# A change to a kernel

A Trainium2 kernel in raw Bass for eight cores. Each change is traced through the code before it is run; then its result is given, and at the end why.

## The inputs

From the reference program:

~~~python
D_MODEL = 2048
BATCH = 1
SEQ = 256
DEPTH = 1
NSA_HEADS = 16
NSA_KV_HEADS = 4
NSA_Q_PER_KV = NSA_HEADS // NSA_KV_HEADS
NSA_HEAD_DIM = 128
CMP_BLOCK = 32
CMP_STRIDE = 16
SLC_BLOCK = 64
SLC_TOP = 16
WINDOW = 512
Q_BLOCK = 128
ROPE_THETA = 500000.0
ROPE_DIM = NSA_HEAD_DIM // 4
SSM_D_INNER = D_MODEL
SSM_HEAD_DIM = 64
SSM_HEADS = SSM_D_INNER // SSM_HEAD_DIM
SSM_GROUPS = 4
SSM_HEADS_PER_GROUP = SSM_HEADS // SSM_GROUPS
SSM_STATE = 128
SSM_CONV = 4
SSM_CHUNK = 128
SSM_CONV_CH = SSM_D_INNER + 2 * SSM_GROUPS * SSM_STATE
PEER_HEADS = 8
PEER_N_KEYS = 128
PEER_N_EXPERTS = PEER_N_KEYS * PEER_N_KEYS
PEER_D_KEY = 256
PEER_TOPK = 16
TOKEN_BLOCK = 128
Q_COLS = NSA_HEADS * NSA_HEAD_DIM
KV_COLS = 3 * 2 * NSA_KV_HEADS * NSA_HEAD_DIM
NSA_GATE_COLS = 3 * NSA_HEADS
Z_COLS = SSM_D_INNER
XBC_COLS = SSM_CONV_CH
DT_COLS = SSM_HEADS
MERGE_COLS = 2 * D_MODEL
IN_SIZES = (Q_COLS, KV_COLS, NSA_GATE_COLS, Z_COLS, XBC_COLS, DT_COLS, MERGE_COLS)
EPS = 1e-6
~~~

The reference program's inputs, by name, type and shape, before any split over the cores:

~~~text
x: float32 [1, 256, 2048]
attn_norm: float32 [1, 2048]
w_in: float32 [1, 2048, 14416]
gate_bias: float32 [1, 2, 2048]
nsa_cmp_pos: float32 [1, 2, 32, 128]
nsa_cmp_w1: float32 [1, 2, 4096, 128]
nsa_cmp_b1: float32 [1, 2, 128]
nsa_cmp_w2: float32 [1, 2, 128, 128]
ssm_conv_w: float32 [1, 4, 3072]
ssm_conv_b: float32 [1, 3072]
ssm_dt_bias: float32 [1, 32]
ssm_a_log: float32 [1, 32]
ssm_d: float32 [1, 32]
ssm_norm: float32 [1, 2048]
w_branch_nsa: float32 [1, 2048, 2048]
w_branch_ssm: float32 [1, 2048, 2048]
w_out: float32 [1, 2048, 2048]
ffn_norm: float32 [1, 2048]
peer_w_q: float32 [1, 2048, 2048]
peer_sub_keys: float32 [1, 8, 2, 128, 128]
peer_u: float32 [1, 16384, 2048]
peer_v: float32 [1, 16384, 2048]
final_norm: float32 [2048]
~~~

## The kernel

This version passes the check below. Parts that the changes do not touch are left out, as marked.

~~~python
from contextlib import ExitStack
import numpy as np
import concourse.bass as bass
from concourse import mybir
from concourse.alu_op_type import AluOpType as ALU
ACT = mybir.ActivationFunctionType
AX = mybir.AxisListType
F32 = mybir.dt.float32
F32R = mybir.dt.float32r
U32 = mybir.dt.uint32
I32 = mybir.dt.int32
P = 128
CORES = 8
D = 2048
KT = D // P
S = 256
ST = S // P
OWN = S // CORES
OWN_AT = S - OWN
J = P // OWN
COLS = D // J
EPS = 1e-6
NEG = -1e30
FLOOR = -3.0e38
HEADS, GROUPS, HD = 16, 4, 128
R = HEADS // GROUPS
SCALE = HD ** -0.5
CB, CS = 32, 16
NC = S // CS - CB // CS + 1
GN = GROUPS * NC
ROPE = HD // 4
THETA = 500000.0
SH, SHG, SPD = 32, 8, 64
CONV = 4
X_T, B_T = 16, 4
PH, NKEY, TOPK = 8, 128, 16
PASSES = PH // J
EXPERTS = PASSES * TOPK
PIECE = 2048
SLOTS = 9
SMALL = SH + 3 * HEADS
AFTER_X = 10
C_IDENT, C_ONES, C_TRI, C_SAME, C_IOTA, C_EYE = 0, P, 2 * P, 3 * P, 4 * P, 4 * P + 16
C_END = C_EYE + OWN
T_MASK, T_CB, T_C01, T_TRI, T_QCOS, T_QSIN = 0, S, S + NC, S + 2 * NC, S + 2 * NC + ST * OWN, \
    S + 2 * NC + ST * OWN + ROPE // 2
T_END = T_QSIN + ROPE // 2
V_AN, V_CW, V_CBI, V_B1, V_POS, V_DTB, V_AL, V_D, V_W2 = 0, 16, 112, 136, 138, 202, 234, 266, 298
V_END = V_W2 + 2 * P
O_SN, O_FFN, O_FIN, O_X = range(4)
def stream_order():
    of = lambda kind, n=KT: [(kind, i) for i in range(n)]
    def spread_over(heavy, light):
        out, taken = [], 0
        for n, piece in enumerate(heavy):
            upto = (n + 1) * len(light) // len(heavy)
            out += [piece] + light[taken:upto]
            taken = upto
        return out
# ... lines 60 to 64 left out
STREAM = stream_order()
AT = {piece: n for n, piece in enumerate(STREAM)}
N_STREAM = len(STREAM)
HEAVY = [piece for piece in STREAM if piece[0] in ("cmpk", "cmpv", "slck", "wink", "v", "b", "x")]
FEATURE = ["cmpk", "cmpv", "slck", "wink", "b", "x"]
OWN_PRODUCTS = ["q", "z", "mg0", "c", "mg1", "bn", "bs", "wo", "wqa", "wqb"]
LAST = {"q": 15, "z": 15, "mg0": 15, "c": 3, "mg1": 15, "bn": 15, "bs": 15, "wo": 15, "wqa": 7, "wqb": 7}
READ_BY = {"q": ("q_raw", 1), "z": ("z_ready", 1), "mg0": ("gate_ready", 1), "c": ("c_kept", 1), "mg1": ("gate_ready", 2),
           "bn": ("bn_gated", 1), "bs": ("bs_gated", 1), "wo": ("x2_ready", 1)}
FIRST_OUT = {"cmpk": 0, "cmpv": 4, "slck": 8, "wink": 12, "v": 16, "b": 20, "x": 24}
K_AT = {"cmpk": 0, "slck": 4, "wink": 8, "cmpv": 12}
def shape_constants():
    r = np.arange(P)
    keep = np.zeros((P, C_END), np.float32)
    keep[:, C_IDENT:C_IDENT + P] = np.eye(P)
    keep[:, C_ONES:C_ONES + P] = 1
    keep[:, C_TRI:C_TRI + P] = r[:, None] <= r[None, :]
    keep[:, C_SAME:C_SAME + P] = r[:, None] % OWN == r[None, :] % OWN
    keep[:, C_IOTA:C_IOTA + 16] = np.arange(16)[None, :]
    t = np.arange(OWN)
    keep[:, C_EYE:C_EYE + OWN] = r[:, None] + (ST - 1) * P == OWN_AT + t[None, :]
    return keep
def core_tables(core):
# ... lines 88 to 97 left out
    for st in range(ST):
        at = r[:, None] + st * P
# ... lines 100 to 103 left out
    key_table = np.concatenate([np.tile(np.cos(ang), (2, 1)), np.concatenate([-np.sin(ang), np.sin(ang)])], axis=1)
    own = ang[:, OWN_AT:].T
    table[:, T_QCOS:T_QCOS + half] = np.tile(np.cos(own), (J, 1))
    table[:, T_QSIN:T_QSIN + half] = np.tile(np.sin(own), (J, 1))
    return table, key_table.astype(np.float32)
class Steps:
    def __init__(self, eng, sem):
        self.eng, self.sem, self.n = eng, sem, 0
    def mark(self, ins):
        self.n += 1
        ins.then_inc(self.sem, 1)
    def wait(self):
        self.eng.wait_ge(self.sem, self.n)
    def __call__(self, ins):
        self.mark(ins)
        self.wait()
    def apart(self, ins):
        self(ins)
        self.eng.nop(nofuse=True)
def build(nc, a):
    with ExitStack() as ctx:
        def sb(name, n, dt=F32, stack=ctx):
            return stack.enter_context(nc.sbuf_tensor(name + "_sb", [P, n], dt))
        def sem(name):
            return ctx.enter_context(nc.semaphore(name))
# ... lines 129 to 144 left out
        q_row, z_row, g0_row, g1_row, sq_row = (sb(n, COLS) for n in ("q_row", "z_row", "g0_row", "g1_row", "sq_row"))
        c_pre = q_row[:, 0:S]
        qT = sb("qT", 512)
        oT = qT
        late_rows = late[:, 0:4 * COLS]
        x2_row, h2_row, fT = (late[:, n * COLS:(n + 1) * COLS] for n in (4, 5, 6))
        kc, vc = sb("kc", GN), sb("vc", GROUPS * HD)
        dtT = conv_buf[:, 0:S]
        hid_row, hid = xs_buf[:, 0:P], xs_buf[:, P:P + 2 * GN]
        const, table, par = sb("const", C_END), sb("table", T_END), sb("par", V_END)
        dt_s = sb("dt_s", 64 * 9)
        key_table, blocks = sb("key_table", 2 * S), sb("blocks", P)
        stat = sb("stat", 160)
        pick = sb("pick", 4 * OWN)
        gate = sb("gate", 64)
        expert = sb("expert", EXPERTS, I32)
        dot, act_row, choice_gate = sb("dot", EXPERTS), sb("act_row", EXPERTS), sb("choice_gate", EXPERTS)
        bank = [ctx.enter_context(nc.psum_tensor(f"bank{i}", [P, 512], F32)) for i in range(8)]
        ident, ones, tri, same = (const[:, c:c + P] for c in (C_IDENT, C_ONES, C_TRI, C_SAME))
        iota16 = const[:, C_IOTA:C_IOTA + 16]
        own_eye = const[:, C_EYE:C_EYE + OWN]
        own_tri = table[:, T_TRI:T_TRI + ST * OWN]
        def own_par(k):
            return late_rows[:, k * COLS:(k + 1) * COLS]
        def slot_ap(n, width=PIECE):
            at = (n % SLOTS) * PIECE
            return ring[:, at:at + width]
        bias_rows = {"mg0": g0_row[0:J, :], "mg1": g1_row[0:J, :]}
# ... lines 173 to 175 left out
        probs = [tok[:, b * 512:(b + 1) * 512] for b in range(2)]
        probs_T = [tok[:, 1024 + b * 512:1024 + (b + 1) * 512] for b in range(2)]
        cmp_probs, cmp_probs_T = tok[:, 2048:2048 + GN], tok[:, 2112:2112 + GROUPS * P]
        def sq_sum(c):
            return mT[:, (4 + c) * S:(5 + c) * S]
        def rot_tmp(n):
            return tok[0:ROPE, (n % 2) * 512:(n % 2 + 1) * 512]
        h_rep = kT[:, 0:D]
        top = kT[:, D:2 * D]
        sub_keys = vtok
        landed = [sem(f"landed{k}") for k in range(SLOTS)]
        gathered = [sem(f"gathered{k}") for k in range(SLOTS)]
        piece_used = sem("piece_used")
        hi_ready, lo_ready = sem("hi_ready"), sem("lo_ready")
        tile_kept = sem("tile_kept")
        v_step, a_step = sem("v_step"), sem("a_step")
        x_in = [sem(f"x_in{c}") for c in range(4)]
        E = {}
        def ev(name):
            if name not in E:
                E[name] = sem(name)
            return E[name]
        block = ctx.enter_context(nc.Block())
        def out_of(kind, i):
            return FIRST_OUT[kind] + i
        def own_no(kind):
            return OWN_PRODUCTS.index(kind)
        def lo_ap(n):
            at = (n % SLOTS) * PIECE
            return ring_lo[:, at:at + PIECE]
        def hi_of(m):
            return w_hi[:, (m % 2) * PIECE:(m % 2 + 1) * PIECE]
        def wait_used(eng, kind, i):
            eng.wait_ge(piece_used, AT[kind, i] + 1)
        def wait_product(eng, kind):
            wait_used(eng, kind, LAST[kind])
        def own_bank(kind):
            return bank[2 + own_no(kind) % 2]
# ... lines 214 to 216 left out
        gathers.append(("v", EXPERTS - 1))
        def gather_no(kind, e):
            return N_STREAM + gathers.index((kind, e))
        def gather_round(n):
            return (n - N_STREAM) // SLOTS + 1
        @block.sync
        def _(sp):
            for c in range(4):
                sp.dma_start(tok[:, c * 1024:(c + 1) * 1024], a["x_T"][:, c * 1024:(c + 1) * 1024]).then_inc(x_in[c], 16)
            for n, (kind, i) in enumerate(STREAM):
                if n >= SLOTS:
                    sp.wait_ge(piece_used, n - SLOTS + 1)
                width = KT * SMALL if kind == "small" else PIECE
                sp.dma_start(slot_ap(n, width), a[kind][i]).then_inc(landed[n % SLOTS], 16)
            sp.wait_ge(ev("out_ready"), 1)
            sp.dma_start(a["out"], h2_row).then_inc(ev("stored"), 16)
            sp.wait_ge(ev("stored"), 16)
        @block.tensor
        def _(pe):
            def use_piece(n):
                pe.wait_ge(landed[n % SLOTS], 16 * (n // SLOTS + 1))
            def wait_bank_read(o):
                if 2 <= o < FIRST_OUT["b"] + 2:
                    pe.wait_ge(tile_kept, o - 1)
                elif o >= 2:
                    pe.wait_ge(ev("conv"), o - 1 - FIRST_OUT["b"])
# ... lines 243 to 274 left out
            def own_h(k):
                return h_end[:, k * 64 + 64 - OWN:(k + 1) * 64]
            def wait_own_bank_read(kind):
                if own_no(kind) >= 2:
                    name, count = READ_BY[OWN_PRODUCTS[own_no(kind) - 2]]
                    pe.wait_ge(ev(name), count)
            def own_piece(n, kind, i, lhs, per=1):
                b, w, cols = own_bank(kind), slot_ap(n), COLS // per
                use_piece(n)
                if i == 0:
                    wait_own_bank_read(kind)
                for k in range(per):
                    kt = i * per + k
                    for j in range(J):
                        at = k * J * cols + j * cols
                        mm = pe.matmul(b[j * OWN:(j + 1) * OWN, 0:cols], lhs(kt), w[:, at:at + cols],
                                       start=(kt == 0), stop=(kt == KT - 1 and kind not in bias_rows))
                mm.then_inc(piece_used, 1)
            def add_bias(kind):
                pe.wait_ge(ev("bias_in"), 48)
                for j in range(J):
                    mm = pe.matmul(own_bank(kind)[j * OWN:(j + 1) * OWN, :], blocks[0:J, j * OWN:(j + 1) * OWN],
                                   bias_rows[kind], start=False, stop=True)
                mm.then_inc(ev("biased"), 1)
            def spread_norms():
                pe.wait_ge(ev("norms_in"), 16)
                pe.wait_ge(ev("conv"), B_T + X_T)
                pe.wait_ge(ev("m_ready"), ST)
                for n in range(3):
                    pe.matmul(bank[(0, 1, 6)[n]][:, :], blocks[0:J, :], norm_rows[:, n * COLS:(n + 1) * COLS], start=True, stop=True)\
                      .then_inc(ev("norm_spread"), 1)
            def from_rows(x):
                return lambda kt: x[:, (kt % J) * P + (kt // J) * OWN:(kt % J) * P + (kt // J + 1) * OWN]
            def turn_rows(x, out, done, n=J):
                for i in range(n):
                    mm = pe.transpose(out[:, i * P:(i + 1) * P], x[:, i * P:(i + 1) * P], ident)
                mm.then_inc(done, 1)
            def c_piece(n, i):
                b, w = own_bank("c"), slot_ap(n)
                use_piece(n)
                if i == 0:
                    wait_own_bank_read("c")
                for k in range(4):
                    kt = i * 4 + k
                    for u in range(2):
                        mm = pe.matmul(b[u * 64:(u + 1) * 64, 0:S], h_end[:, kt * 64:(kt + 1) * 64],
                                       w[:, k * 512 + u * S:k * 512 + (u + 1) * S],
                                       start=(kt == 0), stop=(kt == KT - 1))
                mm.then_inc(piece_used, 1)
# ... lines 324 to 337 left out
            def w1_piece(n, m):
                w = slot_ap(n)
                use_piece(n)
                if m == 0:
                    pe.wait_ge(ev("placed"), 2)
                for l in range(8):
                    at = m * 8 + l
                    for c in range(2):
                        mm = pe.matmul(bank[7][c * 64:c * 64 + GN, 0:P], placed[c][:, at * GN:(at + 1) * GN],
                                       w[:, (l * 2 + c) * P:(l * 2 + c + 1) * P], start=(at == 0), stop=(at == CB - 1))
                mm.then_inc(piece_used, 1)
            def turn_hidden():
                pe.wait_ge(ev("hid_kept"), 2)
                pe.transpose(bank[6][:, 0:P], hid_row[:, :], ident).then_inc(ev("hid_turned"), 1)
            def compress_out():
                pe.wait_ge(ev("hid_ready"), 2)
                w2 = par[:, V_W2:V_W2 + 2 * P]
                pe.matmul(bank[7][:, 0:GN], w2[:, 0:P], hid[:, 0:GN], start=True, stop=True).then_inc(ev("kc_done"), 1)
                for g in range(GROUPS):
                    mm = pe.matmul(bank[6][0:NC, g * P:(g + 1) * P], hid[:, GN + g * NC:GN + (g + 1) * NC],
                                   w2[:, P:2 * P], start=True, stop=True)
                mm.then_inc(ev("vc_done"), 1)
            def q_group(g):
                return qT[:, g * P:(g + 1) * P]
            def cmp_scores():
                pe.wait_ge(ev("q_kept"), 1)
                pe.wait_ge(ev("kc_kept"), 1)
                pe.wait_ge(ev("vc_kept"), 1)
                for g in range(GROUPS):
                    mm = pe.matmul(bank[7][:, g * NC:(g + 1) * NC], q_group(g), kc[:, g * NC:(g + 1) * NC],
                                   start=True, stop=True)
                mm.then_inc(ev("cmp_scores"), 1)
            def scores(g):
                pe.wait_ge(ev("k_roped"), 6)
                if g >= 2:
                    pe.wait_ge(ev("scored"), g - 1)
                for b in range(2):
                    at = (K_AT[("slck", "wink")[b]] + g) * S
                    mm = pe.matmul(bank[4 + g % 2][:, b * S:(b + 1) * S], q_group(g), kT[:, at:at + S],
                                   start=True, stop=True)
                mm.then_inc(ev("scores"), 1)
            def turn_cmp_probs():
                pe.wait_ge(ev("cmp_probs"), 1)
                for g in range(GROUPS):
                    mm = pe.transpose(bank[6][0:NC, g * P:(g + 1) * P], cmp_probs[:, g * NC:(g + 1) * NC], ident)
                mm.then_inc(ev("cmp_turned"), 1)
            def turn_probs(g):
                pe.wait_ge(ev("probs"), g + 1)
                if g == 0:
                    pe.wait_ge(ev("cmp_probs_kept"), 1)
                else:
                    pe.wait_ge(ev("probs_kept"), g)
                turn_rows(probs[g % 2], bank[6], ev("probs_turned"))
            def attend(g):
                pe.wait_ge(ev("probs_kept"), g + 1)
                pe.wait_ge(tile_kept, FIRST_OUT["b"])
                o, pt = bank[7][:, g * P:(g + 1) * P], probs_T[g % 2]
                for b in range(2):
                    for st in range(ST):
                        at = (b * ST + st) * 512 + g * P
                        pe.matmul(o, vtok[:, at:at + P], pt[:, (b * ST + st) * P:(b * ST + st + 1) * P],
                                  start=(b + st == 0), stop=False)
                pe.matmul(o, vc[0:NC, g * P:(g + 1) * P], cmp_probs_T[0:NC, g * P:(g + 1) * P], start=False, stop=True)\
                  .then_inc(ev("attended"), 1)
            def turn_dt():
                pe.wait_ge(ev("dt_kept"), 1)
                for st in range(ST):
                    mm = pe.matmul(bank[4][:, st * SH:(st + 1) * SH], dtT[:, st * P:(st + 1) * P], same[:, 0:SH],
                                   start=True, stop=True)
                mm.then_inc(ev("dt_turned"), 1)
            def decay_sums():
                pe.wait_ge(ev("dta_ready"), 1)
                dta = dt_s[:, 64:128]
                pe.matmul(bank[4][:, 64:96], tri, dta[:, 0:SH], start=True, stop=True)
                pe.matmul(bank[4][:, 96:128], ones, dta[:, 0:SH], start=True, stop=False)
                pe.matmul(bank[4][:, 96:128], tri, dta[:, SH:2 * SH], start=False, stop=True).then_inc(ev("acs_sum"), 1)
            def own_decay_sums():
                pe.wait_ge(ev("own_sums"), 1)
                pe.wait_ge(ev("gates"), 1)
                for half in range(2):
                    mm = pe.matmul(bank[5 + half][:, :], ones, own_sums[:, half * 512:(half + 1) * 512], start=True, stop=True)
                mm.then_inc(ev("own_acs"), 1)
            def turn_c():
                pe.wait_ge(ev("c_kept"), 1)
                pe.wait_ge(ev("scored"), GROUPS)
                for v in range(2):
                    mm = pe.transpose(bank[4][:, v * P:(v + 1) * P], c_pre[:, v * P:(v + 1) * P], ident)
                mm.then_inc(ev("c_turned"), 1)
            def c_times_b():
                pe.wait_ge(ev("b_silu"), B_T)
                pe.wait_ge(ev("c_silu"), 1)
                pe.wait_ge(ev("probs_kept"), GROUPS)
                for st in range(ST):
                    for g in range(GROUPS):
                        mm = pe.matmul(bank[6][:, (st * GROUPS + g) * OWN:(st * GROUPS + g + 1) * OWN],
                                       bT[:, g * S + st * P:g * S + (st + 1) * P], c_T[:, g * OWN:(g + 1) * OWN],
                                       start=True, stop=True)
                mm.then_inc(ev("cb_done"), 1)
            def turn_x(i):
                pe.wait_ge(ev("x_silu"), i + 1)
                if i == 0:
                    pe.wait_ge(ev("c_conv_in"), 1)
                if i >= 2:
                    pe.wait_ge(ev("x_kept"), i - 1)
                for st in range(ST):
                    mm = pe.transpose(bank[4 + i % 2][:, st * P:(st + 1) * P],
                                      xs_buf[:, (i % 2) * S + st * P:(i % 2) * S + (st + 1) * P], ident)
                mm.then_inc(ev("x_turned"), 1)
            def ssm_out():
# ... lines 447 to 457 left out
                mm.then_inc(ev("y_done"), 1)
            def join_rows(x, out, done):
                pe.matmul(out[:, 0:1], same, x, start=True, stop=True).then_inc(done, 1)
            pe.wait_ge(ev("const_in"), 16)
            for c in range(4):
# ... lines 463 to 561 left out
                    pe.wait_ge(ev("sub_keys_in"), 16)
                else:
                    pe.wait_ge(ev("key_scores_kept"), s)
                for c in range(2):
                    for j in range(J):
                        at = ((s * J + j) * 2 + c) * NKEY
                        mm = pe.matmul(bank[5][j * OWN:(j + 1) * OWN, c * NKEY:(c + 1) * NKEY],
                                       qT[:, c * P + j * OWN:c * P + (j + 1) * OWN], sub_keys[:, at:at + NKEY],
                                       start=True, stop=True)
                mm.then_inc(ev("key_scores"), 1)
            pe.wait_ge(ev("h_rep_kept"), J)
            for j in range(J):
                pe.matmul(bank[0][j * OWN:(j + 1) * OWN, :], ident[:, j * OWN:(j + 1) * OWN], x2_row, start=True, stop=False)
            for e in range(EXPERTS):
                n = gather_no("v", e)
                pe.wait_ge(gathered[n % SLOTS], 16 * gather_round(n))
                pe.wait_ge(ev("picked"), e + 1)
                for j in range(J):
                    mm = pe.matmul(bank[0][j * OWN:(j + 1) * OWN, :], pick[:, (e % 4) * OWN:(e % 4 + 1) * OWN],
                                   slot_ap(n)[:, j * COLS:(j + 1) * COLS], start=False, stop=(e == EXPERTS - 1))
                mm.then_inc(ev("v_used"), 1)
            pe.wait_ge(ev("x3_sq"), 1)
            join_rows(stat[:, 0:1], bank[6], ev("x3_sum"))
        @block.gpsimd
        def _(pool):
            pool.wait_ge(ev("sq_ready"), 4)
            pool.dma_start(blocks[0:J, :], a["blocks"]).then_inc(ev("bias_in"), 16)
            for n, kind in enumerate(bias_rows):
                pool.dma_start(bias_rows[kind], a["row_par"][:, n * COLS:(n + 1) * COLS]).then_inc(ev("bias_in"), 16)
            for c in range(4):
                pool.wait_ge(ev("h_ready"), c + 1)
                pool.tensor_copy(h_end[:, c * 256:(c + 1) * 256].rearrange("p (k t) -> p k t", k=4),
                                 tok[:, c * 1024:(c + 1) * 1024].rearrange("p (k t) -> p k t", k=4)[:, :, S - 64:S])\
                    .then_inc(ev("h_end"), 1)
            wait_used(pool, "x", X_T - 1)
            pool.dma_start(norm_rows, a["row_par"][:, 2 * COLS:]).then_inc(ev("norms_in"), 16)
            pool.dma_start(own_par(O_X), a["own_x"]).then_inc(ev("own_x_in"), 16)
            pool.wait_ge(ev("m_ready"), ST)
            pool.dma_start(sub_keys[:, :], a["sub_keys"]).then_inc(ev("sub_keys_in"), 16)
            for m, (kind, e) in enumerate(gathers):
                n = N_STREAM + m
                if kind == "u" and e % TOPK == 0:
                    pool.wait_ge(ev("expert_ready"), e // TOPK + 1)
                if m < SLOTS:
                    pool.wait_ge(piece_used, n - SLOTS + 1)
                else:
                    last_kind, last = gathers[m - SLOTS]
                    pool.wait_ge(ev("u_used" if last_kind == "u" else "v_used"), last + 1)
                pool.indirect_dma_start(slot_ap(n), None, a["peer_" + kind],
                                        bass.IndirectOffsetOnAxis(ap=expert[:, e:e + 1], axis=0))\
                    .then_inc(gathered[n % SLOTS], 16)
        @block.scalar
        def _(act):
            st = Steps(act, a_step)
            act.dma_start(par[:, :], a["par"]).then_inc(ev("par_in"), 16)
            act.dma_start(const[:, :], a["const"]).then_inc(ev("const_in"), 16)
            def copy(out, x):
                return act.activation(out, x, ACT.Copy)
            def root(src, count):
                act.wait_ge(ev(src), count)
                act.activation(stat[:, 2:3], stat[:, 1:2], ACT.Sqrt).then_inc(ev(src + "_root"), 1)
            for c in range(4):
                act.wait_ge(x_in[c], 16)
# ... lines 625 to 630 left out
            def split_hi(m):
                n = AT[HEAVY[m]]
                act.wait_ge(landed[n % SLOTS], 16 * (n // SLOTS + 1))
                if m >= 2:
                    wait_used(act, *HEAVY[m - 2])
                copy(hi_of(m), slot_ap(n)).then_inc(hi_ready, 1)
            split_hi(0)
            for c in range(4):
                act.wait_ge(ev("h_ready"), c + 1)
                copy(h_hi[:, c * 1024:(c + 1) * 1024], tok[:, c * 1024:(c + 1) * 1024]).then_inc(ev("h_hi"), 1)
            def keep_dt():
                wait_used(act, "small", 0)
                copy(dtT[:, :], bank[6][:, 0:S]).then_inc(ev("dt_kept"), 1)
                act.activation(gate[:, 0:12], bank[5][:, 0:12], ACT.Sigmoid).then_inc(ev("gates"), 1)
            def keep_tile(kind, i):
                wait_used(act, kind, i)
                if out_of(kind, i) == 0:
                    act.wait_ge(ev("x_sum"), 1)
                at = (K_AT[kind] + i) * S
                copy(kT[:, at:at + S], bank[out_of(kind, i) % 2][:, 0:S]).then_inc(tile_kept, 1)
            def keep_values(b):
                wait_used(act, "v", 4 * b + 3)
                for t in range(ST):
                    copy(vtok[:, (b * ST + t) * 512:(b * ST + t + 1) * 512], bank[t][:, :]).then_inc(tile_kept, 1)
            def silu_b(g):
                act.wait_ge(ev("conv"), g + 1)
                act.activation(bT[:, g * S:(g + 1) * S], conv_buf[:, (g % 2) * S:(g % 2 + 1) * S], ACT.Silu)\
                   .then_inc(ev("b_silu"), 1)
            def silu_x(i):
                act.wait_ge(ev("conv"), B_T + i + 1)
                if i >= 2:
                    act.wait_ge(ev("x_turned"), i - 1)
                act.activation(xs_buf[:, (i % 2) * S:(i % 2 + 1) * S],
                               conv_buf[:, ((B_T + i) % 2) * S:((B_T + i) % 2 + 1) * S], ACT.Silu)\
                   .then_inc(ev("x_silu"), 1)
            def keep_x(i):
                act.wait_ge(ev("x_turned"), i + 1)
                copy(tok[:, :].rearrange("p (s f) -> p s f", s=ST)[:, :, i * P:(i + 1) * P],
                     bank[4 + i % 2][:, 0:S].rearrange("p (s f) -> p s f", s=ST)).then_inc(ev("x_kept"), 1)
            def exp_scores(g):
                act.wait_ge(ev("scored"), g + 1)
                for b in range(2):
                    part = probs[g % 2][:, b * S:(b + 1) * S]
                    act.activation(part, part, ACT.Exp, bias=stat[:, 16 + g * 2 + b:17 + g * 2 + b],
                                   accum_out=stat[:, 32 + g * 2 + b:33 + g * 2 + b]).then_inc(ev("exps"), 1)
            def keep_probs(g):
                act.wait_ge(ev("probs_turned"), g + 1)
                if g >= 2:
                    act.wait_ge(ev("attended"), g - 1)
                copy(probs_T[g % 2], bank[6][:, :]).then_inc(ev("probs_kept"), 1)
            def gate_of(kind, row, n):
                act.wait_ge(ev("biased"), n)
                act.activation(row, own_bank(kind)[:, :], ACT.Sigmoid).then_inc(ev("gate_ready"), 1)
            def keep_norms():
                for n in range(3):
                    act.wait_ge(ev("norm_spread"), n + 1)
                    copy(own_par(n), bank[(0, 1, 6)[n]][:, :]).then_inc(ev("norm_kept"), 1)
            for n, (kind, i) in enumerate(STREAM[:AT["bs", 0]]):
                if (kind, i) in HEAVY[:-1]:
# ... lines 690 to 737 left out
                elif (kind, i) == ("v", 7):
                    act.wait_ge(ev("cmp_scored"), 1)
                    for g in range(GROUPS):
                        part = cmp_probs[:, g * NC:(g + 1) * NC]
                        act.activation(part, part, ACT.Exp, bias=stat[:, 48 + g:49 + g],
                                       accum_out=stat[:, 56 + g:57 + g]).then_inc(ev("cmp_exps"), 1)
                    exp_scores(0)
                elif (kind, i) == ("b", 0):
# ... lines 746 to 784 left out
            for j in range(J):
                act.wait_ge(ev("h_rep"), j + 1)
                copy(h_rep[:, j * COLS:(j + 1) * COLS], bank[(0, 1, 6, 7)[j]][:, :]).then_inc(ev("h_rep_kept"), 1)
            for s, kind in enumerate(("wqa", "wqb")):
                wait_product(act, kind)
# ... lines 790 to 793 left out
                copy(qT[:, 0:2 * P], bank[4][:, 0:2 * P]).then_inc(ev("pqT_kept"), 1)
                if s == 0:
                    act.wait_ge(ev("choice_in"), 1)
                    act.activation(choice_gate[:, 0:TOPK], choice_gate[:, 0:TOPK], ACT.Exp).then_inc(ev("choice_exp"), 1)
            for e in range(EXPERTS):
                if e == EARLY:
                    act.wait_ge(ev("choice_in"), 2)
                    act.activation(choice_gate[:, TOPK:2 * TOPK], choice_gate[:, TOPK:2 * TOPK], ACT.Exp)\
                       .then_inc(ev("choice_exp"), 1)
                act.wait_ge(ev("u_used"), e + 1)
                act.activation(act_row[:, e:e + 1], dot[:, e:e + 1], ACT.Gelu).then_inc(ev("acted"), 1)
            act.activation(stat[:, 5:6], ones[:, 0:1], ACT.Sqrt)
            act.wait_ge(ev("v_used"), EXPERTS)
            act.activation(sq_row[:, :], bank[0][:, :], ACT.Square, accum_out=stat[:, 0:1]).then_inc(ev("x3_sq"), 1)
            root("x3_var", 1)
        @block.vector
        def _(v):
            st = Steps(v, v_step)
            def inverse_root(var, root, tmp, out):
                st(v.reciprocal(out, root))
                st(v.tensor_tensor(tmp, out, out, ALU.mult))
                st(v.tensor_tensor(tmp, tmp, var, ALU.mult))
                st(v.tensor_scalar(tmp, tmp, -0.5, 1.5, ALU.mult, ALU.add))
                st(v.tensor_tensor(out, out, tmp, ALU.mult))
            def row_rstd(total, n, name):
                v.tensor_scalar(stat[:, 1:2], total, 1.0 / n, EPS, ALU.mult, ALU.add).then_inc(ev(name), 1)
                v.wait_ge(ev(name), 1)
                v.wait_ge(ev(name + "_root"), 1)
                inverse_root(stat[:, 1:2], stat[:, 2:3], stat[:, 3:4], stat[:, 4:5])
# ... lines 823 to 832 left out
            v.wait_ge(ev("x_sum"), 1)
            v.tensor_scalar(mT[:, 0:S], bank[7][:, 0:S], 1.0 / D, EPS, ALU.mult, ALU.add).then_inc(ev("x_var"), 1)
            v.wait_ge(ev("x_var"), 1)
            v.wait_ge(ev("x_root"), 1)
            r1 = mT[:, 3 * S:4 * S]
            inverse_root(mT[:, 0:S], mT[:, S:2 * S], mT[:, 2 * S:3 * S], r1)
            def split_h(c):
                v.wait_ge(ev("h_hi"), c + 1)
                at = slice(c * 1024, (c + 1) * 1024)
                v.tensor_tensor(h_lo[:, at], tok[:, at], h_hi[:, at].bitcast(F32), ALU.subtract).then_inc(ev("h_lo"), 1)
            def split_lo(m):
                n = AT[HEAVY[m]]
                v.wait_ge(hi_ready, m + 1)
                v.tensor_tensor(lo_ap(n), slot_ap(n), hi_of(m).bitcast(F32), ALU.subtract).then_inc(lo_ready, 1)
            for c in range(4):
                x = tok[:, c * 1024:(c + 1) * 1024].rearrange("p (k t) -> p k t", k=4)
# ... lines 849 to 857 left out
            def dt_bias():
                v.wait_ge(ev("dt_turned"), 1)
                st(v.tensor_tensor(by_tile(dt), by_tile(bank[4][:, 0:64]),
                                   par[:, V_DTB:V_DTB + SH].unsqueeze(1).broadcast_to([P, ST, SH]), ALU.add))
                st(v.tensor_scalar(s_, dt, -1.0, None, ALU.mult))
                v.tensor_tensor(mag, dt, s_, ALU.max).then_inc(ev("dt_in"), 1)
# ... lines 864 to 879 left out
            def running_sums():
                v.wait_ge(ev("acs_sum"), 1)
                v.tensor_copy(acs, bank[4][:, 64:128]).then_inc(ev("acs_kept"), 1)
                v.wait_ge(ev("acs_kept"), 1)
                v.wait_ge(ev("k_roped"), 2)
                v.tensor_tensor(heads(own_sums, 0), over_own(acs, ST - 1), own_eye.unsqueeze(1).broadcast_to([P, SH, OWN]),
                                ALU.mult).then_inc(ev("own_sums"), 1)
            def heads(x, t):
                return x[:, t * SH * OWN:(t + 1) * SH * OWN].rearrange("p (h t) -> p h t", h=SH)
            def over_own(x, t):
                return x[:, t * SH:(t + 1) * SH].unsqueeze(2).broadcast_to([P, SH, OWN])
            def segments():
                v.wait_ge(ev("own_acs"), 1)
                for t in range(ST):
# ... lines 894 to 902 left out
                    half = mT[:, t * SH * OWN:(t + 1) * SH * OWN]
                    v.tensor_scalar(half, half, 0.0, None, ALU.min).then_inc(ev("seg_ready"), 1)
            def decay_times_dt():
                for t in range(ST):
                    v.wait_ge(ev("decay"), t + 1)
                    st(v.tensor_tensor(heads(mT, t), heads(mT, t), over_own(dt, t), ALU.mult))
            def rope_k(n):
# ... lines 910 to 925 left out
                st(v.tensor_tensor(two(k), two(k), over(key_table[0:ROPE, 0:S]), ALU.mult))
                v.tensor_tensor(k, k, other, ALU.add).then_inc(ev("k_roped"), 1)
            def place(c):
                src = K_AT[("cmpk", "cmpv")[c]] * S
# ... lines 930 to 935 left out
                for r in range(CB // CS):
                    pos = par[:, V_POS + c * CB + r * CS:V_POS + c * CB + (r + 1) * CS]
                    for g in range(GROUPS):
                        ins = v.tensor_tensor(out[:, r * CS:(r + 1) * CS, g, :], chunks[:, :, g, r:r + NC],
                                              pos.unsqueeze(2).broadcast_to([P, CS, NC]), ALU.add)
                ins.then_inc(ev("placed"), 1)
            def rope_q():
                v.wait_ge(ev("q_raw"), 1)
# ... lines 944 to 952 left out
                st.mark(v.tensor_tensor(x1, tmp[:, 0], tmp[:, 1], ALU.subtract))
                v.tensor_tensor(x2, tmp[:, 2], tmp[:, 3], ALU.add).then_inc(ev("q_roped"), 1)
                st.wait()
            def keep_q():
                v.wait_ge(ev("q_turned"), 1)
                v.tensor_copy(qT[:, :].rearrange("p (g r t) -> p r g t", g=GROUPS, r=R),
                              bank[4][:, :].rearrange("p (r g t) -> p r g t", g=GROUPS, r=R)).then_inc(ev("q_kept"), 1)
            def cmp_score():
                v.wait_ge(ev("cmp_scores"), 1)
                c3 = cmp_probs.rearrange("p (g n) -> p g n", g=GROUPS)
                st(v.scalar_tensor_tensor(c3, bank[7][:, 0:GN].rearrange("p (g n) -> p g n", g=GROUPS), SCALE,
                                          table[:, T_CB:T_CB + NC].unsqueeze(1).broadcast_to([P, GROUPS, NC]),
                                          ALU.mult, ALU.add))
                v.tensor_reduce(stat[:, 48:52], c3, AX.X, ALU.max, negate=True).then_inc(ev("cmp_scored"), 1)
            def cmp_prob():
                v.wait_ge(ev("cmp_exps"), GROUPS)
                v.wait_ge(ev("gates"), 1)
                c3 = cmp_probs.rearrange("p (g n) -> p g n", g=GROUPS)
                st(v.reciprocal(stat[:, 64:68], stat[:, 56:60]))
                st(v.tensor_tensor(stat[:, 64:68], stat[:, 64:68],
                                   gate[:, 0:12].rearrange("p (g b) -> p b g", b=3)[:, 0], ALU.mult))
                st(v.tensor_tensor(c3, c3, table[:, T_C01:T_C01 + NC].unsqueeze(1).broadcast_to([P, GROUPS, NC]), ALU.mult))
                v.tensor_tensor(c3, c3, stat[:, 64:68].unsqueeze(2).broadcast_to([P, GROUPS, NC]), ALU.mult)\
                 .then_inc(ev("cmp_probs"), 1)
            def score(g):
                v.wait_ge(ev("scores"), g + 1)
                if g >= 2:
                    v.wait_ge(ev("probs_turned"), g - 1)
                p3 = probs[g % 2].rearrange("p (b s) -> p b s", b=2)
                st(v.scalar_tensor_tensor(p3, bank[4 + g % 2][:, :].rearrange("p (b s) -> p b s", b=2), SCALE,
                                          table[:, T_MASK:T_MASK + S].unsqueeze(1).broadcast_to([P, 2, S]),
                                          ALU.mult, ALU.add))
                v.tensor_reduce(stat[:, 16 + 2 * g:18 + 2 * g], p3, AX.X, ALU.max, negate=True).then_inc(ev("scored"), 1)
            def prob(g):
                v.wait_ge(ev("exps"), 2 * g + 2)
                w = stat[:, 72 + 2 * g:74 + 2 * g]
                st(v.reciprocal(w, stat[:, 32 + 2 * g:34 + 2 * g]))
                st(v.tensor_tensor(w, w, gate[:, 3 * g + 1:3 * g + 3], ALU.mult))
                p3 = probs[g % 2].rearrange("p (b s) -> p b s", b=2)
                v.tensor_tensor(p3, p3, w.unsqueeze(2).broadcast_to([P, 2, S]), ALU.mult).then_inc(ev("probs"), 1)
            def conv(tile, n, o):
# ... lines 994 to 1001 left out
                for back in range(1, CONV):
                    ins = v.scalar_tensor_tensor(out[:, back:S], u[:, 0:S - back], w(CONV - 1 - back), out[:, back:S],
                                                 ALU.mult, ALU.add)
                    if back < CONV - 1:
                        st(ins)
                ins.then_inc(ev("conv"), 1)
            def conv_c():
                v.wait_ge(ev("c_turned"), 1)
# ... lines 1010 to 1020 left out
            def mixing():
# ... lines 1022 to 1031 left out
                for t in range(ST):
# ... lines 1033 to 1035 left out
                    if t < ST - 1:
                        ins.then_inc(ev("m_ready"), 1)
                    else:
                        st(ins)
                last = mT[:, (ST - 1) * SH * OWN:ST * SH * OWN]
                v.tensor_tensor(last, last, skip, ALU.add).then_inc(ev("m_ready"), 1)
            for n, (kind, i) in enumerate(STREAM[:AT["bs", 0]]):
                if (kind, i) in HEAVY[:-1]:
# ... lines 1044 to 1108 left out
            v.wait_ge(ev("bs_gated"), 1)
            v.tensor_tensor(g1_row[:, :], g1_row[:, :], g0_row[:, :], ALU.add).then_inc(ev("merged"), 1)
            wait_product(v, "wo")
            v.wait_ge(ev("own_x_in"), 16)
            v.tensor_tensor(x2_row, own_bank("wo")[:, :], own_par(O_X), ALU.add).then_inc(ev("x2_ready"), 1)
            v.wait_ge(ev("x2_ready"), 1)
            v.tensor_tensor_reduce(out=sq_row[:, :], in0=x2_row, in1=x2_row, scale=1.0, scalar=0.0,
                                   op0=ALU.mult, op1=ALU.add, accum_out=stat[:, 0:1]).then_inc(ev("x2_sq"), 1)
            v.wait_ge(ev("x2_sum"), 1)
            row_rstd(bank[6][:, 0:1], D, "x2_var")
# ... lines 1119 to 1130 left out
            def choose(s):
# ... lines 1132 to 1162 left out
                both = ((paf, eq, key0), (pbf, eq2, key1))
                for place_, e, _ in both:
                    st.mark(v.tensor_tensor(mat(e), rows(place_), cols(iota16), ALU.is_equal))
                st.wait()
                for c, (_, e, _) in enumerate(both):
                    st.mark(v.tensor_tensor(mat(e), mat(e), cols(sif[:, c * 16:(c + 1) * 16]), ALU.mult))
                st.wait()
                for _, e, key in both:
                    st.mark(v.tensor_reduce(key, mat(e), AX.X, ALU.add))
                st.wait()
                v.scalar_tensor_tensor(expert[:, s * TOPK:(s + 1) * TOPK], key0, float(NKEY), key1, ALU.mult, ALU.add)\
                 .then_inc(ev("expert_ready"), 1)
                g = choice_gate[:, s * TOPK:(s + 1) * TOPK]
                v.tensor_scalar(g, best, best[:, 0:1], None, ALU.subtract).then_inc(ev("choice_in"), 1)
                v.wait_ge(ev("choice_exp"), s + 1)
                st(v.tensor_reduce(total, g, AX.X, ALU.add))
                st(v.reciprocal(total, total))
                st(v.tensor_scalar(g, g, total, None, ALU.mult))
            def u_dot(e):
                n = gather_no("u", e)
                v.wait_ge(gathered[n % SLOTS], 16 * gather_round(n))
                v.tensor_tensor_reduce(out=slot_ap(n), in0=slot_ap(n), in1=h_rep, scale=1.0, scalar=0.0,
                                       op0=ALU.mult, op1=ALU.add, accum_out=dot[:, e:e + 1]).then_inc(ev("u_used"), 1)
            def pick_own(e):
                v.wait_ge(ev("acted"), e + 1)
                if e >= 4:
                    v.wait_ge(ev("v_used"), e - 3)
                v.tensor_scalar(pick[:, (e % 4) * OWN:(e % 4 + 1) * OWN], same[:, 0:OWN], act_row[:, e:e + 1],
                                choice_gate[:, e:e + 1], ALU.mult, ALU.mult).then_inc(ev("picked"), 1)
            choose(0)
            v.wait_ge(ev("h_rep_kept"), J)
            for e in range(EXPERTS):
                if e == EARLY:
                    choose(1)
                u_dot(e)
                if e > 0:
                    pick_own(e - 1)
            pick_own(EXPERTS - 1)
            v.wait_ge(ev("x3_sum"), 1)
            row_rstd(bank[6][:, 0:1], D, "x3_var")
            v.scalar_tensor_tensor(h2_row, bank[0][:, :], stat[:, 4:5], own_par(O_FIN), ALU.mult, ALU.mult)\
             .then_inc(ev("out_ready"), 1)
EARLY = 3
def feature_tiles(w):
    return w.reshape(KT, P, -1, P).transpose(2, 1, 0, 3).reshape(-1, P, KT * P)
def row_tiles(w, per):
    return w.reshape(KT // per, per, P, -1).transpose(0, 2, 1, 3).reshape(KT // per, P, -1)
def own_layout(x):
    return x.reshape(OWN, J, COLS).transpose(1, 0, 2).reshape(P, COLS)
def columns(x):
    return x.reshape(-1, P).T
def spread(x):
    return np.broadcast_to(x, (P, x.shape[-1]))
def lay_out(x, attn_norm, w_in, gate_bias, nsa_cmp_pos, nsa_cmp_w1, nsa_cmp_b1, nsa_cmp_w2, ssm_conv_w, ssm_conv_b,
            ssm_dt_bias, ssm_a_log, ssm_d, ssm_norm, w_branch_nsa, w_branch_ssm, w_out, ffn_norm, peer_w_q,
            peer_sub_keys, peer_u, peer_v, final_norm):
    at = np.cumsum([0, HEADS * HD, 6 * GROUPS * HD, 3 * HEADS, D, (X_T + 2 * B_T) * P, SH, 2 * D])
# ... lines 1220 to 1227 left out
    assert par.shape[1] == V_END
    shared = {
        "small": row_tiles(np.concatenate([dt, gates], axis=1), KT),
        "cmpk": feature_tiles(branch(0, 0)), "cmpv": feature_tiles(branch(0, 1)),
        "slck": feature_tiles(branch(1, 0)), "wink": feature_tiles(branch(2, 0)),
        "v": np.concatenate([row_tiles(branch(b, 1), 4) for b in (1, 2)]),
        "w1": nsa_cmp_w1[0].reshape(2, 4, 8, P, P).transpose(1, 3, 2, 0, 4).reshape(4, P, PIECE),
        "x": feature_tiles(xbc[:, 0:X_T * P]), "b": feature_tiles(xbc[:, X_T * P:(X_T + B_T) * P]),
        "c": row_tiles(xbc[:, (X_T + B_T) * P:], 4),
        "q": row_tiles(q, 1), "z": row_tiles(z, 1), "mg0": row_tiles(merge[:, 0:D], 1), "mg1": row_tiles(merge[:, D:], 1),
        "bn": row_tiles(w_branch_nsa[0], 1), "bs": row_tiles(w_branch_ssm[0], 1), "wo": row_tiles(w_out[0], 1),
        "wqa": row_tiles(peer_w_q[0][:, 0:D // 2], 2), "wqb": row_tiles(peer_w_q[0][:, D // 2:], 2),
        "peer_u": peer_u[0], "peer_v": peer_v[0],
        "sub_keys": peer_sub_keys[0].transpose(3, 0, 1, 2).reshape(P, 2 * PH * NKEY),
        "const": shape_constants(), "par": par,
        "blocks": (np.arange(J)[:, None] == np.arange(P)[None, :] // OWN).astype(np.float32),
        "row_par": np.concatenate([p.reshape(J, COLS) for p in (gate_bias[0, 0], gate_bias[0, 1], ssm_norm[0], ffn_norm[0],
                                                                final_norm)], axis=1),
    }
    shared = {("w_" + n if n in AT_KINDS else n): np.ascontiguousarray(w) for n, w in shared.items()}
    each = []
    for core in range(CORES):
        table, key_table = core_tables(core)
        own = x[0][core * OWN:(core + 1) * OWN]
        seen = np.concatenate([np.zeros((OWN_AT - core * OWN, D), np.float32), x[0][:(core + 1) * OWN]])
# ... lines 1253 to 1256 left out
AT_KINDS = {kind for kind, _ in STREAM}
def kernel(**inputs):
# ... lines 1259 to 1262 left out
    d = {n: nc.dram_tensor(n, x.shape, F32, kind="ExternalInput").ap() for n, x in {**shared, **each[0]}.items()}
# ... lines 1264 to 1266 left out
    a["out"] = nc.dram_tensor("out", (P, COLS), F32, kind="ExternalOutput").ap()
# ... lines 1268 to 1272 left out
~~~

## The check

Each version is built for the chip and then run in the instruction-level simulator with its race detector on. The run must end, and the outputs must be finite and agree with the reference within bounds. A version can fail by a data race, a semaphore race, a deadlock, NaN or inf, wrong values, a read of memory that it has not written, or a refusal by the build. The simulator fills memory that was never written with NaN and refuses most reads of bytes that still belong to an earlier tile. The race detector takes semaphore waits and drains, with what follows from them, as order. Queue order serves between TensorE's matmuls and transposes, except in the row-tile case below; on another engine it does not order a compute instruction's write after an earlier compute instruction's read, whatever the distance. It also counts as data races, when nothing orders them, two engines on one PSUM bank and 32-partition quadrant, reads included; two matmuls from different row tiles of one tiling mode into one bank and quadrant; and two Pool instructions in which different Q7 cores both read or both write the same 16 partitions, the cores being counted from each operand's start partition. A wait on an engine's compute instruction covers its earlier compute instructions. Most reads of SBUF or PSUM bytes last written under another tensor's name are refused, padding included.

## Change 1, to the kernel above

~~~diff
--- before.py
+++ after.py
@@ -39,6 +39,7 @@
 PIECE = 2048
 SLOTS = 9
 SMALL = SH + 3 * HEADS
+QUARTERS, QUARTER = 4, 512
 AFTER_X = 10
 C_IDENT, C_ONES, C_TRI, C_SAME, C_IOTA, C_EYE = 0, P, 2 * P, 3 * P, 4 * P, 4 * P + 16
 C_END = C_EYE + OWN
@@ -157,7 +158,7 @@
         stat = sb("stat", 160)
         pick = sb("pick", 4 * OWN)
         gate = sb("gate", 64)
-        expert = sb("expert", EXPERTS, I32)
+        expert, last_rows = sb("expert", EXPERTS, I32), sb("last_rows", QUARTERS, I32)
         dot, act_row, choice_gate = sb("dot", EXPERTS), sb("act_row", EXPERTS), sb("choice_gate", EXPERTS)
         bank = [ctx.enter_context(nc.psum_tensor(f"bank{i}", [P, 512], F32)) for i in range(8)]
         ident, ones, tri, same = (const[:, c:c + P] for c in (C_IDENT, C_ONES, C_TRI, C_SAME))
@@ -185,6 +186,7 @@
         sub_keys = vtok
         landed = [sem(f"landed{k}") for k in range(SLOTS)]
         gathered = [sem(f"gathered{k}") for k in range(SLOTS)]
+        last_in = [sem(f"last_in{q}") for q in range(QUARTERS)]
         piece_used = sem("piece_used")
         hi_ready, lo_ready = sem("hi_ready"), sem("lo_ready")
         tile_kept = sem("tile_kept")
@@ -572,16 +574,35 @@
             pe.wait_ge(ev("h_rep_kept"), J)
             for j in range(J):
                 pe.matmul(bank[0][j * OWN:(j + 1) * OWN, :], ident[:, j * OWN:(j + 1) * OWN], x2_row, start=True, stop=False)
-            for e in range(EXPERTS):
+            for e in range(EXPERTS - 1):
                 n = gather_no("v", e)
                 pe.wait_ge(gathered[n % SLOTS], 16 * gather_round(n))
                 pe.wait_ge(ev("picked"), e + 1)
+                by_block = slot_ap(n).rearrange("p (q j c) -> p j q c", q=QUARTERS, j=J)
                 for j in range(J):
-                    mm = pe.matmul(bank[0][j * OWN:(j + 1) * OWN, :], pick[:, (e % 4) * OWN:(e % 4 + 1) * OWN],
-                                   slot_ap(n)[:, j * COLS:(j + 1) * COLS], start=False, stop=(e == EXPERTS - 1))
+                    mm = pe.matmul(bank[0][j * OWN:(j + 1) * OWN, :].rearrange("p (q c) -> p q c", q=QUARTERS),
+                                   pick[:, (e % 4) * OWN:(e % 4 + 1) * OWN], by_block[:, j], start=False, stop=False)
                 mm.then_inc(ev("v_used"), 1)
-            pe.wait_ge(ev("x3_sq"), 1)
-            join_rows(stat[:, 0:1], bank[6], ev("x3_sum"))
+            def last_quarter(q):
+                e = EXPERTS - 1
+                pe.wait_ge(last_in[q], 16)
+                for j in range(J):
+                    at = q * QUARTER + j * P
+                    mm = pe.matmul(bank[0][j * OWN:(j + 1) * OWN, q * P:(q + 1) * P],
+                                   pick[:, (e % 4) * OWN:(e % 4 + 1) * OWN], slot_ap(gather_no("v", e))[:, at:at + P],
+                                   start=False, stop=True)
+                mm.then_inc(ev("quarter_done"), 1)
+            def join_quarter(q):
+                pe.wait_ge(ev("x3_sq"), q + 1)
+                mm = pe.matmul(bank[6][:, 0:1], same, stat[:, 80 + q:81 + q], start=(q == 0), stop=(q == QUARTERS - 1))
+                if q == QUARTERS - 1:
+                    mm.then_inc(ev("x3_sum"), 1)
+            pe.wait_ge(ev("picked"), EXPERTS)
+            for q in range(QUARTERS):
+                last_quarter(q)
+                if q > 0:
+                    join_quarter(q - 1)
+            join_quarter(QUARTERS - 1)
         @block.gpsimd
         def _(pool):
             pool.wait_ge(ev("sq_ready"), 4)
@@ -607,9 +628,17 @@
                 else:
                     last_kind, last = gathers[m - SLOTS]
                     pool.wait_ge(ev("u_used" if last_kind == "u" else "v_used"), last + 1)
-                pool.indirect_dma_start(slot_ap(n), None, a["peer_" + kind],
-                                        bass.IndirectOffsetOnAxis(ap=expert[:, e:e + 1], axis=0))\
-                    .then_inc(gathered[n % SLOTS], 16)
+                if (kind, e) == ("v", EXPERTS - 1):
+                    pool.wait_ge(ev("last_rows_ready"), 1)
+                    for q in range(QUARTERS):
+                        pool.indirect_dma_start(slot_ap(n)[:, q * QUARTER:(q + 1) * QUARTER], None,
+                                                a["peer_v"].rearrange("e (q c) -> (e q) c", q=QUARTERS),
+                                                bass.IndirectOffsetOnAxis(ap=last_rows[:, q:q + 1], axis=0))\
+                            .then_inc(last_in[q], 16)
+                else:
+                    pool.indirect_dma_start(slot_ap(n), None, a["peer_" + kind],
+                                            bass.IndirectOffsetOnAxis(ap=expert[:, e:e + 1], axis=0))\
+                        .then_inc(gathered[n % SLOTS], 16)
         @block.scalar
         def _(act):
             st = Steps(act, a_step)
@@ -803,8 +832,10 @@
                 act.wait_ge(ev("u_used"), e + 1)
                 act.activation(act_row[:, e:e + 1], dot[:, e:e + 1], ACT.Gelu).then_inc(ev("acted"), 1)
             act.activation(stat[:, 5:6], ones[:, 0:1], ACT.Sqrt)
-            act.wait_ge(ev("v_used"), EXPERTS)
-            act.activation(sq_row[:, :], bank[0][:, :], ACT.Square, accum_out=stat[:, 0:1]).then_inc(ev("x3_sq"), 1)
+            for q in range(QUARTERS):
+                act.wait_ge(ev("quarter_done"), q + 1)
+                act.activation(sq_row[:, q * P:(q + 1) * P], bank[0][:, q * P:(q + 1) * P], ACT.Square,
+                               accum_out=stat[:, 80 + q:81 + q]).then_inc(ev("x3_sq"), 1)
             root("x3_var", 1)
         @block.vector
         def _(v):
@@ -1172,6 +1203,12 @@
                 st.wait()
                 v.scalar_tensor_tensor(expert[:, s * TOPK:(s + 1) * TOPK], key0, float(NKEY), key1, ALU.mult, ALU.add)\
                  .then_inc(ev("expert_ready"), 1)
+                if s == PASSES - 1:
+                    st(v.scalar_tensor_tensor(total, key0[:, TOPK - 1:TOPK], float(NKEY), key1[:, TOPK - 1:TOPK],
+                                              ALU.mult, ALU.add))
+                    for q in range(QUARTERS):
+                        ins = v.tensor_scalar(last_rows[:, q:q + 1], total, float(QUARTERS), float(q), ALU.mult, ALU.add)
+                    ins.then_inc(ev("last_rows_ready"), 1)
                 g = choice_gate[:, s * TOPK:(s + 1) * TOPK]
                 v.tensor_scalar(g, best, best[:, 0:1], None, ALU.subtract).then_inc(ev("choice_in"), 1)
                 v.wait_ge(ev("choice_exp"), s + 1)
@@ -1198,10 +1235,19 @@
                 if e > 0:
                     pick_own(e - 1)
             pick_own(EXPERTS - 1)
+            for q in range(QUARTERS):
+                v.wait_ge(ev("quarter_done"), q + 1)
+                cols_q = slice(q * P, (q + 1) * P)
+                st.mark(v.tensor_tensor(x2_row[:, cols_q], bank[0][:, cols_q], own_par(O_FIN)[:, cols_q], ALU.mult))
             v.wait_ge(ev("x3_sum"), 1)
-            row_rstd(bank[6][:, 0:1], D, "x3_var")
-            v.scalar_tensor_tensor(h2_row, bank[0][:, :], stat[:, 4:5], own_par(O_FIN), ALU.mult, ALU.mult)\
-             .then_inc(ev("out_ready"), 1)
+            v.tensor_scalar(stat[:, 1:2], bank[6][:, 0:1], 1.0 / D, EPS, ALU.mult, ALU.add).then_inc(ev("x3_var"), 1)
+            v.wait_ge(ev("x3_var"), 1)
+            v.wait_ge(ev("x3_var_root"), 1)
+            var, y, tmp = stat[:, 1:2], stat[:, 4:5], stat[:, 3:4]
+            st(v.reciprocal(y, stat[:, 2:3]))
+            st(v.scalar_tensor_tensor(tmp, y, var, y, ALU.mult, ALU.mult))
+            st(v.tensor_scalar(tmp, tmp, -0.5, 1.5, ALU.mult, ALU.add))
+            v.tensor_scalar(h2_row, x2_row, y, tmp, ALU.mult, ALU.mult).then_inc(ev("out_ready"), 1)
 EARLY = 3
 def feature_tiles(w):
     return w.reshape(KT, P, -1, P).transpose(2, 1, 0, 3).reshape(-1, P, KT * P)
@@ -1237,7 +1283,8 @@
         "q": row_tiles(q, 1), "z": row_tiles(z, 1), "mg0": row_tiles(merge[:, 0:D], 1), "mg1": row_tiles(merge[:, D:], 1),
         "bn": row_tiles(w_branch_nsa[0], 1), "bs": row_tiles(w_branch_ssm[0], 1), "wo": row_tiles(w_out[0], 1),
         "wqa": row_tiles(peer_w_q[0][:, 0:D // 2], 2), "wqb": row_tiles(peer_w_q[0][:, D // 2:], 2),
-        "peer_u": peer_u[0], "peer_v": peer_v[0],
+        "peer_u": peer_u[0],
+        "peer_v": peer_v[0].reshape(-1, J, QUARTERS, P).transpose(0, 2, 1, 3).reshape(-1, D),
         "sub_keys": peer_sub_keys[0].transpose(3, 0, 1, 2).reshape(P, 2 * PH * NKEY),
         "const": shape_constants(), "par": par,
         "blocks": (np.arange(J)[:, None] == np.arange(P)[None, :] // OWN).astype(np.float32),
~~~

### Trace

**Step 1. Hunks in order.**
- Constants: QUARTERS=4, QUARTER=512.
- SBUF: new tensor `last_rows`, [128,4] I32.
- Semaphores: `last_in[0..3]`.
- TensorE tail: v products e=0..30 with 3-D views of `bank[0]`; the last expert in quarters (`quarter_done`); row sums in quarters on `bank[6]` from `stat[:,80:84]`.
- Pool: the gather of ("v",31) becomes four gathers indexed by `last_rows`.
- ScalarE: four Squares over column quarters of `bank[0]`.
- VectorE `choose`: on s=1 writes `total`, then `last_rows`, and increments `last_rows_ready`.
- VectorE tail: four products of `bank[0]` quarters into `x2_row`, then a shortened root and the output.
- Host: `peer_v` columns permuted.

**Step 2. Does the permuted layout match its readers?** Original column d = j*512 + q*128 + c. After `reshape(-1, J, QUARTERS, P).transpose(0, 2, 1, 3)` it sits at q*512 + j*128 + c. `by_block` splits as (q j c) and takes [:, j], so its column (q,c) is original j*512 + q*128 + c, written to bank column q*128 + c. For e=0, 15 and 30 the output is [32,4,128], 512 columns, one bank. In the last expert, `at = q * QUARTER + j * P`: q=0,j=0 gives 0; q=2,j=1 gives 1152; q=3,j=3 gives 1920, ending at 2048. Output columns are q*128 to (q+1)*128. Values agree.

**Step 3. Are the gather indices right and written in time?** `total` = key0[:,15]*128 + key1[:,15], and `last_rows[:,q]` = 4*total + q, at most 4*16383+3 = 65535, exact in fp32. The table viewed as "(e q) c" has 65536 rows of 512, so the index is in range. `expert` column 31 comes from s=1, position 15, the same keys. `st(...)` completes `total` before the four `tensor_scalar` read it. Pool waits for `last_rows_ready` >= 1, placed on the fourth; that covers the other three.

**Step 4. Can the later write of `total` overtake those reads?** `st(v.tensor_reduce(total, g, ...))` follows with `v.wait_ge(ev("choice_exp"), s + 1)` before it. For s=1 ScalarE reaches `choice_exp` 2 only after `choice_in` 2, which is incremented by a VectorE instruction later than the four reads. A wait on that instruction covers its earlier ones, so the order holds. Where `total` lies is in a left-out part of the VectorE code; an overlap with `best` or the keys cannot be judged.

**Step 5. Do the counts still meet?** `v_used` now ends at 31. `pick_own(31)` needs 28. The last gather is m=63 and its slot waits on gathers[54], which cannot be ("v",31), since that is the last entry; so at most 31 is asked of `v_used`. ScalarE's old wait for 32 is gone. `gathered` for the last slot round has no waiter left. `x3_var_root` is still raised by `root("x3_var", 1)` after `x3_var`. The TensorE order is last(0), last(1), join(0), last(2), join(1), last(3), join(2), join(3); join(q) needs `x3_sq` q+1, which needs only `quarter_done` q+1, already issued. No cycle appears.

**Step 6. Who holds `bank[0]` between quarters?** Each quarter's four matmuls write all four quadrants of `bank[0]`:
`pe.matmul(bank[0][j * OWN:(j + 1) * OWN, q * P:(q + 1) * P], ...)`, j=0..3.
Before it stands only `pe.wait_ge(last_in[q], 16)`.

First trip: q=0 finishes and `quarter_done` becomes 1. ScalarE passes `act.wait_ge(ev("quarter_done"), 1)` and reads `bank[0][:, 0:128]` on 128 partitions. TensorE meanwhile goes to last_quarter(1), which waits for `last_in[1]` and then writes `bank[0][:, 128:256]`. Does any wait put that write after the Square of quarter 0? `join_quarter(0)`, the first to wait on `x3_sq` >= 1, is issued after last_quarter(1). So nothing does. The columns differ, yet the bank and all four quadrants are the same. The Trainium skill's PSUM page says that guarding goes by bank and quadrant, not by address, and that disjoint columns in a bank still collide.

Middle trip: last_quarter(2) follows join(0), so it is after Square 0, but nothing orders it against Square 1 (`x3_sq` 2). Last trip: last_quarter(3) follows join(1) and is unordered against Square 2. VectorE's readers are no better: no wait of TensorE covers them at all.

**Step 7. ScalarE against VectorE on the same bank.** VectorE waits on the same count: `v.wait_ge(ev("quarter_done"), q + 1)` followed by `v.tensor_tensor(x2_row[:, cols_q], bank[0][:, cols_q], ...)`. Square q waits for `quarter_done` q+1 as well. For q=0 both become free on one increment, and both read `bank[0][:, 0:128]` on all partitions. VectorE waits for `x3_sum` only after its four products, and ScalarE never waits for VectorE here before `root`. Two reads by different engines on one bank and quadrant are counted as a race, and no timing of the gathers can order this pair. In the earlier code the VectorE read came after `x3_sum`, which followed `x3_sq`, so that pair was ordered; the new tail drops that chain.

**Step 8. Remaining places.**
- `x2_row` is overwritten after `quarter_done` 1, which lies behind the identity matmuls that read it; its last reader is therefore done.
- The final `tensor_scalar` reads `x2_row` after `st(...)` waits whose count includes the four marks.
- `scalar_tensor_tensor(tmp, y, var, y, ...)` gives y*y*var, and the output is x2*y*(1.5 - 0.5*y*y*var): the same Newton correction. Two fp32 pointer scalars share a dtype.
- `stat[:,80:84]` lies past columns 72..79 used by `prob`; each column is written by its Square before its join reads it.
- `bank[6]` column 0: start on q=0, added to for q=1..3; bank 0 matmuls between them do not clear bank 6's bits.
- The four row sums add to the full square sum.
- VectorE takes one PSUM input per product, which is legal.
- The Pool gathers write disjoint slot columns, each with its own semaphore.

**Step 9. Weighing.** Layout, indices, counts and arithmetic hold on the printed lines. The `bank[0]` accesses do not: ScalarE's Square and VectorE's product on each quarter are unordered on every schedule, and TensorE's next quarter is unordered against both. The run should otherwise proceed to finite, correct-looking values, so the forecast is that the race detector reports a PSUM bank conflict on `bank[0]`. The unseen place of `total` is a lesser doubt.

Verdict before the run: it fails with a data race (chance of passing: 3 in 100).

### Result

The version failed with a data race.

~~~text
PsumBankConflict: PSUM bank conflict (core 0): DVE READ(bank0) and the earlier PE WRITE(bank0) both use PSUM bank 0, partitions 0-31, and nothing orders them: the earlier instruction is PE instruction #3032 and engine DVE is only synchronized with PE instructions through #3031.
Prior Instruction I-3892 :  PE Matmult wait:S[last_in1]>=16 out=[dt.float32@bank0_set+128:[[512, 32], [1, 128]]] in=[dt.float32@ring_sb_set+2560:[[18432, 128], [1, 128]], dt.float32@pick_sb_set+96:[[128, 128], [1, 32]]] start_tensor_calc=False stop_tensor_calc=True tile_size=(128, 32) tile_position=(0, 0) 
Current Instruction I-5579 : DVE TensorTensor wait:S[quarter_done]>=1 out=[dt.float32@late_sb_set+2048:[[4096, 128], [1, 128]]] in=[dt.float32@bank0_set:[[512, 128], [1, 128]], dt.float32@late_sb_set+1024:[[4096, 128], [1, 128]]] op=AluOpType.mult  update:S[v_step]++1
~~~

## Trying a fix

Step 6 found it: DVE I-5579 reads quarter 0 of bank0 after PE #3031, while I-3892, PE #3032, writes quarter 1 behind `last_in1` only. The repair must also order step 7's Square against that product, then hold the next quarter's matmuls for both readers.

~~~diff
--- before.py
+++ after.py
@@ -587,4 +587,6 @@
                 e = EXPERTS - 1
                 pe.wait_ge(last_in[q], 16)
+                if q > 0:
+                    pe.wait_ge(ev("quarter_kept"), q)
                 for j in range(J):
                     at = q * QUARTER + j * P
@@ -1237,7 +1239,8 @@
             pick_own(EXPERTS - 1)
             for q in range(QUARTERS):
-                v.wait_ge(ev("quarter_done"), q + 1)
+                v.wait_ge(ev("x3_sq"), q + 1)
                 cols_q = slice(q * P, (q + 1) * P)
-                st.mark(v.tensor_tensor(x2_row[:, cols_q], bank[0][:, cols_q], own_par(O_FIN)[:, cols_q], ALU.mult))
+                v.tensor_tensor(x2_row[:, cols_q], bank[0][:, cols_q], own_par(O_FIN)[:, cols_q], ALU.mult)\
+                 .then_inc(ev("quarter_kept"), 1)
             v.wait_ge(ev("x3_sum"), 1)
             v.tensor_scalar(stat[:, 1:2], bank[6][:, 0:1], 1.0 / D, EPS, ALU.mult, ALU.add).then_inc(ev("x3_var"), 1)
~~~

Each quarter now runs matmuls, Square, product, then the next matmuls, so `bank[0]` has one user at a time. No cycle arises: `x3_sq` q+1 needs only `quarter_done` q+1. The wait after `reciprocal` covers the unmarked products before `x2_row` is read. One more semaphore is a small risk; the left-out place of `total` and use of `stat[:, 80:84]` could still hide a second fault. Chance of passing: 87 in 100.

The patched version stopped with an error in the simulator.

~~~text
RuntimeError: I-3893: start=False matmul into bank0 outside an open accumulation group in that PSUM bank (none started, already stopped, or the data belongs to another group): missing start=True?
~~~

### A second try, on top of the first

The bank conflict is no longer reported; the first patch ordered the three engines, and a second fault of the change shows. I-3893 is likely quarter 1's first matmul, since I-3892 held that place and one wait was added before it. In `last_quarter`, each quarter uses `start=False, stop=True`. Quarter 0 therefore stops the group in every quadrant of bank0 that the identity matmuls opened, and quarter 1 adds with no group open. A `start=True` alone would drop the running sum. This repair gives each quarter its own whole group. So expert 30 stops the old group, VectorE copies the sum to `x2_row`, and each quarter starts from that copy through `ident`. This avoids reading bank0 inside an open group, which moving `stop` to quarter 3 would need.

~~~diff
--- before.py
+++ after.py
@@ -582,13 +582,15 @@
                 for j in range(J):
                     mm = pe.matmul(bank[0][j * OWN:(j + 1) * OWN, :].rearrange("p (q c) -> p q c", q=QUARTERS),
-                                   pick[:, (e % 4) * OWN:(e % 4 + 1) * OWN], by_block[:, j], start=False, stop=False)
+                                   pick[:, (e % 4) * OWN:(e % 4 + 1) * OWN], by_block[:, j], start=False,
+                                   stop=(e == EXPERTS - 2))
                 mm.then_inc(ev("v_used"), 1)
             def last_quarter(q):
                 e = EXPERTS - 1
                 pe.wait_ge(last_in[q], 16)
-                if q > 0:
-                    pe.wait_ge(ev("quarter_kept"), q)
+                pe.wait_ge(ev("quarter_kept"), q + 1)
                 for j in range(J):
                     at = q * QUARTER + j * P
+                    pe.matmul(bank[0][j * OWN:(j + 1) * OWN, q * P:(q + 1) * P], ident[:, j * OWN:(j + 1) * OWN],
+                              x2_row[:, q * P:(q + 1) * P], start=True, stop=False)
                     mm = pe.matmul(bank[0][j * OWN:(j + 1) * OWN, q * P:(q + 1) * P],
                                    pick[:, (e % 4) * OWN:(e % 4 + 1) * OWN], slot_ap(gather_no("v", e))[:, at:at + P],
@@ -1238,4 +1240,6 @@
                     pick_own(e - 1)
             pick_own(EXPERTS - 1)
+            v.wait_ge(ev("v_used"), EXPERTS - 1)
+            v.tensor_copy(x2_row, bank[0][:, :]).then_inc(ev("quarter_kept"), 1)
             for q in range(QUARTERS):
                 v.wait_ge(ev("x3_sq"), q + 1)
~~~

Each quarter opens and closes its own group before it is read. `quarter_kept` counts the copy first, so quarter q waits for q+1: the copy, then product q-1. The copy waits for `v_used` 31, which needs only `picked` 31. Product q overwrites `x2_row` columns whose matmuls `quarter_done` covers. The remaining risks are the extra fp32 pass through `ident`, the open `bank[6]` group, and left-out lines of `choose`. Chance of passing: 88 in 100.

The patched version passed the check.

The run confirms both repairs under the check; the patched version was not run on a chip. It cures the conflict by ordering each quarter's matmuls, Square and product, and gives up their overlap on `bank[0]`. It adds a copy and sixteen identity matmuls. The quarter gathers stay. The second forecast's "needs only `picked` 31" is false: `pe.wait_ge(gathered[n % SLOTS], 16 * gather_round(n))` also precedes the matmuls of each of the experts 0 to 30.

## Why change 1 failed

Different columns of one bank do not help: the Trainium skill's PSUM page guards by bank and 32-partition quadrant, and the check states the same rule. Before the change, one chain protected these lines. The Square waited for `v_used` 32, which followed every matmul of the sum, and VectorE read `bank[0]` only after `x3_sum`, which followed the Square.

The second rule concerns groups. In this kernel the simulator refuses a `start=False` matmul where the group in its bank and quadrant has already been stopped. Before the change `stop=(e == EXPERTS - 1)` closed each quadrant's group once, on its last matmul. By the PSUM page's account `last_mm` has no observable effect on hardware, so this second fault is one that the simulator reports. On that account the second patch answers the simulator's rule, and the race is mended by the first.

A run of the failing version on the chip could go wrong: that page measured colliding reads returning wrong data and error 1004. Whether these accesses overlap in time was not run.

The trace in hindsight. Step 6 decided the first result: "VectorE's readers are no better: no wait of TensorE covers them at all" is the reported pair. Step 7 adds another race, Square q against the product on the same `quarter_done`; the code supports it, the message does not name it, and the patched version orders the pair through `x3_sq`. The trace missed the group that `last_quarter` closes on quarter 0, so step 9's "The run should otherwise proceed to finite, correct-looking values" did not hold in the simulator once the race was mended. Step 8's last reader of `x2_row` and step 4's place of `total` rest partly on left-out lines; the patched version keeps the `last_rows` code unchanged and passed.

To carry over. When a PSUM result is consumed in column pieces while TensorE still writes later pieces, check that each piece's readers and the next writes are ordered or use different banks or quadrants, that two engines reading one bank and quadrant are ordered against each other, and that no piece's `stop=True` closes a group to which a later piece still adds with `start=False`.
